# A change to a kernel

A Trainium2 kernel in Tile for eight cores. Each change is traced through the code before it is run; then its result is given, and at the end why.

## The inputs

From the reference program:

~~~python
D_MODEL = 1024
BATCH = 1
SEQ = 1024
DEPTH = 1
NSA_HEADS = 8
NSA_KV_GROUPS = 2
NSA_GROUP = NSA_HEADS // NSA_KV_GROUPS
NSA_HEAD_DIM = 64
ROPE_DIM = NSA_HEAD_DIM // 4
ROPE_THETA = 500000.0
CMP_BLOCK = 32
CMP_STRIDE = 16
CMP_HIDDEN = 256
SLC_BLOCK = 64
SLC_TOPK = 16
WINDOW = 512
Q_BLOCK = 128
RET_HEADS = 4
RET_QK_DIM = 128
RET_V_DIM = 256
RET_CHUNK = 128
RET_ROPE_THETA = 10000.0
D_FF = 2816
CONV_WIDTH = 3
EPS = 1e-6
NEG = -1e30
NSA_Q_W = NSA_HEADS * NSA_HEAD_DIM
NSA_KV_W = NSA_KV_GROUPS * NSA_HEAD_DIM
RET_QK_W = RET_HEADS * RET_QK_DIM
RET_V_W = RET_HEADS * RET_V_DIM
IN_SPLITS = (NSA_Q_W, 6 * NSA_KV_W, 3 * NSA_HEADS, RET_QK_W, RET_QK_W, RET_V_W, RET_V_W, 2 * D_MODEL)
IN_PROJ_W = sum(IN_SPLITS)
kernel_name = 'hybrid_nsa_retention_convffn'
_drawn_inputs = setup_float32
def setup_float32(seed: int = 0) -> dict:
    key = jax.random.key(0)
    ks = jax.random.split(key, 20)
    f32 = jnp.float32
    L = DEPTH
    def nrm(k, shape, fan_in):
        return jax.random.normal(k, shape, f32) * (fan_in ** -0.5)
    def gain(k, shape):
        return 1.0 + 0.02 * jax.random.normal(k, shape, f32)
    return {
        'x': jax.random.normal(ks[0], (BATCH, SEQ, D_MODEL), f32),
        'norm_mix_w': gain(ks[1], (L, D_MODEL)),
        'w_in': nrm(ks[2], (L, D_MODEL, IN_PROJ_W), D_MODEL),
        'cmp_pe_k': 0.02 * jax.random.normal(ks[3], (L, CMP_BLOCK, NSA_HEAD_DIM), f32),
        'cmp_w1_k': nrm(ks[4], (L, CMP_BLOCK * NSA_HEAD_DIM, CMP_HIDDEN), CMP_BLOCK * NSA_HEAD_DIM),
        'cmp_w2_k': nrm(ks[5], (L, CMP_HIDDEN, NSA_HEAD_DIM), CMP_HIDDEN),
        'cmp_pe_v': 0.02 * jax.random.normal(ks[6], (L, CMP_BLOCK, NSA_HEAD_DIM), f32),
        'cmp_w1_v': nrm(ks[7], (L, CMP_BLOCK * NSA_HEAD_DIM, CMP_HIDDEN), CMP_BLOCK * NSA_HEAD_DIM),
        'cmp_w2_v': nrm(ks[8], (L, CMP_HIDDEN, NSA_HEAD_DIM), CMP_HIDDEN),
        'w_nsa_branch': nrm(ks[9], (L, NSA_Q_W, D_MODEL), NSA_Q_W),
        'ret_gn_w': gain(ks[10], (L, RET_HEADS, RET_V_DIM)),
        'w_ret_branch': nrm(ks[11], (L, RET_V_W, D_MODEL), RET_V_W),
        'w_mix_out': nrm(ks[12], (L, D_MODEL, D_MODEL), D_MODEL),
        'norm_ffn_w': gain(ks[13], (L, D_MODEL)),
        'w_ffn_up': nrm(ks[14], (L, D_MODEL, 2 * D_FF), D_MODEL),
        'ffn_conv_w': nrm(ks[15], (L, CONV_WIDTH, 2 * D_FF), CONV_WIDTH),
        'ffn_conv_b': 0.01 * jax.random.normal(ks[16], (L, 2 * D_FF), f32),
        'w_ffn_down': nrm(ks[17], (L, D_FF, D_MODEL), D_FF),
        'norm_final_w': gain(ks[18], (D_MODEL,)),
    }
def setup_float32(seed=0):
    import zlib
    import numpy as np
    out = dict(_drawn_inputs(seed))
    spreads = {}
    factors = {'norm_mix_w': 3.577,
     'cmp_pe_k': 64.0,
     'cmp_pe_v': 64.0,
     'ret_gn_w': 8.0,
     'norm_ffn_w': 11.746,
     'ffn_conv_b': 24.031,
     'norm_final_w': 8.435}
    for name, (base, spread) in spreads.items():
        noise = np.random.default_rng([zlib.crc32(name.encode()), seed]).standard_normal(out[name].shape)
        drawn = base * np.exp(spread * noise) if base else spread * noise
        out[name] = jnp.asarray(drawn.astype(out[name].dtype))
    for name, factor in factors.items():
        out[name] = (out[name] * factor).astype(out[name].dtype)
    return out
def setup_inputs():
    return {k: jnp.asarray(v).astype(jnp.bfloat16) for k, v in setup_float32(0).items()}
~~~

## The kernel

This version passes the check below.

~~~python
import numpy as np
import ml_dtypes
from contextlib import ExitStack
import concourse.bass as bass
import concourse.tile as tile
from concourse import mybir
BF = mybir.dt.bfloat16
F32 = mybir.dt.float32
ACT = mybir.ActivationFunctionType
ALU = mybir.AluOpType
AX = mybir.AxisListType
NPBF = ml_dtypes.bfloat16
S = 1024
EPS = 1e-6
NEG = -1e30
FF = 352
GROUPS = [list(range(8))]
def input_shard_spec():
    q = ("core_b", "hbm")
    return {
        "cmp_w1_k": (None, None, q),
        "cmp_w1_v": (None, None, q),
        "cmp_w2_k": (None, q, None),
        "cmp_w2_v": (None, q, None),
    }
def _rope(dim, theta):
    half = dim // 2
    inv = np.power(np.float32(theta), -np.arange(half, dtype=np.float32) / half)
    ang = np.arange(S, dtype=np.float32)[:, None] * inv[None, :].astype(np.float32)
    return np.cos(ang).astype(np.float64), np.sin(ang).astype(np.float64)
def _tables():
    ident = np.eye(128)
    p = np.arange(128)
    diag = np.where(p[None, :] > p[:, None], NEG, 0.0)
    far = np.where(p[None, :] <= p[:, None], NEG, 0.0)
    swap_r = np.zeros((128, 128))
    for d in range(64):
        swap_r[d + 64, d] = -1.0
        swap_r[d, d + 64] = 1.0
    causal01 = (p[None, :] >= p[:, None]).astype(np.float64)
    t = np.arange(S)
    c = np.arange(128)
    cmp_ok = (16 * c[None, :] + 31 <= t[:, None]) & (c[None, :] < 63)
    cmp_bias = np.where(cmp_ok, 0.0, NEG)
    cmp_tc = cmp_bias[:, 0:64].reshape(8, 128, 64).transpose(1, 0, 2).reshape(128, 512)
    masks = np.concatenate([diag, diag.T, far, far.T, swap_r, causal01, cmp_tc], axis=1)
    cn, sn = _rope(16, 500000.0)
    rope_n = np.concatenate([cn, cn, -sn, sn], axis=1).reshape(8, 128, 32).transpose(1, 0, 2)
    cr, sr = _rope(128, 10000.0)
    cr = np.concatenate([cr.T, cr.T], 0)
    sr = np.concatenate([sr.T, sr.T], 0)
    ret = np.zeros((4, 4, 128, S))
    for h in range(4):
        lg = np.log1p(-np.exp2(-5.0 - h))
        qd = np.exp(lg * t)[None, :]
        kd = np.exp(-lg * t)[None, :] * (128.0 ** -0.5)
        ret[h, 0], ret[h, 1] = cr * qd, sr * qd
        ret[h, 2], ret[h, 3] = cr * kd, sr * kd
    pick = np.zeros((3, 64, S))
    for b in range(3):
        pick[b, b] = 1.0
    valid0 = (p >= 31).astype(np.float32)[:, None]
    return dict(
        ident=ident.astype(NPBF), masks=masks.astype(NPBF), cmp_ct=cmp_bias.T.astype(NPBF).copy(),
        rope_n=rope_n.astype(np.float32).copy(), ret=ret.reshape(4, 4 * 128, S).astype(NPBF),
        valid0=valid0, pick=pick.astype(NPBF),
    )
def kernel(tc, ins, outs):
    nc = tc.nc
    T = {k: nc.inline_tensor(v, name="tab_" + k) for k, v in _tables().items()}
    x = ins["x"][0]
    w_in = ins["w_in"][0].rearrange("(k p) c -> p k c", p=128)
    out = outs[0][0]
    pid = nc.sync.snap(nc.sync.partition_id())
    grp = nc.sync.snap(pid // 4)
    rh = nc.sync.snap(pid // 2)
    vpid = nc.vector.snap(nc.vector.partition_id())
    vg4 = nc.vector.snap((vpid // 4) * 4)
    vg = nc.vector.snap(vpid // 4)
    vp2 = nc.vector.snap((vpid // 2) * 2)
    mm = nc.tensor.matmul
    V, A, PE = nc.vector, nc.scalar, nc.tensor
    D = nc.sync.dma_start
    DA = nc.scalar.dma_start
    K = tc.keep_in_program_order
    def KD(**k):
        return K(D(**k))
    def KA(**k):
        return K(DA(**k))
    es = ExitStack()
    with tc.manual_schedule(engines={mybir.EngineType.PE}), es:
        W = es.enter_context(tc.sbuf_pool(name="W", bufs=1))
        psA = es.enter_context(tc.psum_pool(name="psA", bufs=4))
        psB = es.enter_context(tc.psum_pool(name="psB", bufs=1))
        psC = es.enter_context(tc.psum_pool(name="psC", bufs=2))
        psD = es.enter_context(tc.psum_pool(name="psD", bufs=1))
        def bank(shape=(128, 512), dt=F32):
            return psA.tile(list(shape), dt, name="bank", tag="bank")
        def fbank(shape=(128, 512), dt=F32):
            return psB.tile(list(shape), dt, name="fbank", tag="fbank")
        def cbank(shape=(128, 512), dt=F32):
            return psC.tile(list(shape), dt, name="cbank", tag="cbank")
        def dbank(shape=(128, 512), dt=F32):
            return psD.tile(list(shape), dt, name="dbank", tag="dbank")
        def exchange(dst, src, pat, how):
            with tc.collective(replica_groups=GROUPS, shared_outs=[dst], sems=1) as cc:
                (recv,) = cc.sems
                inc = cc.remote_dma_broadcast_einops(dst, src, remote_sem=recv, **{how: pat})
                cc.wait_inc(recv, inc, acquire=[dst])
        def allgather(dst, src):
            exchange(dst, src, "R p f -> S p R f", "repeat")
        def gather(pairs):
            with tc.collective(replica_groups=GROUPS, shared_outs=[d for d, _ in pairs], sems=len(pairs)) as cc:
                incs = [cc.remote_dma_broadcast_einops(d, s_, remote_sem=sem, repeat="R p f -> S p R f") for (d, s_), sem in zip(pairs, cc.sems)]
                for (d, _), sem, inc in zip(pairs, cc.sems, incs):
                    cc.wait_inc(sem, inc, acquire=[d])
        def wt(shape, name, dt=BF, pool=None, **k):
            return (pool or W).tile(list(shape), dt, name=name, **k)
        ident = wt([128, 128], "ident")
        msk = wt([128, 6 * 128 + 512], "msk")
        m_diag, m_diagT, m_far, m_farT, swap_r, causal01 = (msk[:, z * 128:(z + 1) * 128] for z in range(6))
        cmp_tc = msk[:, 768:1280].rearrange("p (i c) -> p i c", c=64)
        wret = wt([128, 8, 1024], "wret", tag="wret")
        wnsa = wt([128, 4, 1024], "wnsa")
        wmix = wt([128, 8, 1024], "wmix")
        orT = wt([128, 8, 128], "orT")
        hTa = wt([128, 8, 4, 128], "hTa", tag="bigA")
        hTb = wt([128, 8, 4, 128], "hTb", tag="bigB")
        xT = wt([128, 8, 128], "xT")
        ones_bf = wt([128, 128], "ones_bf")
        cvec = wt([8, FF], "cvec")
        nvec = wt([8, 128], "nvec")
        cvT = wt([128, 3, 8], "cvT", F32)
        wnf = wt([128, 8], "wnf", F32)
        V.memset(ones_bf[:], 1.0)
        cneg = wt([128, 8], "cneg", F32)
        V.memset(cneg[:], -0.5)
        epsb = wt([128, 1], "epsb", F32)
        V.memset(epsb[:], EPS)
        early, half = ExitStack(), ExitStack()
        S1 = half.enter_context(tc.sbuf_pool(name="S1", bufs=1))
        X = half.enter_context(tc.sbuf_pool(name="X", bufs=3))
        E = early.enter_context(tc.sbuf_pool(name="E", bufs=1))
        xt = wt([128, 1024], "xt", pool=E)
        wnm = wt([128, 1024], "wnm", pool=E)
        wkv = wt([128, 8, 768], "wkv", pool=E)
        wq3 = wt([128, 8, 196], "wq3", pool=E)
        tabq = wt([128, 8, 32], "tabq", F32, pool=E)
        tabk = wt([128, 1, 32], "tabk", F32, pool=E)
        wqr = wt([128, 8, 128], "wqr", pool=E)
        wkr = wt([128, 8, 128], "wkr", pool=E)
        tabr = wt([128, 4, S], "tabr", pool=E)
        wgr = wt([128, 8, 128], "wgr", pool=S1)
        wgm = wt([128, 8, 256], "wgm", pool=S1)
        w1 = wt([128, 32, 128], "w1", pool=S1)
        w2 = wt([128, 128], "w2", pool=S1)
        pe2 = wt([32, 128], "pe2", pool=S1)
        peT = wt([128, 32], "peT", pool=S1)
        gnwb = wt([128, 128], "gnwb", pool=S1)
        valid0 = wt([128, 1], "valid0", F32, pool=S1)
        cmp_ct = wt([128, S], "cmp_ct", pool=S1)
        def wslice(dst, off, n):
            KD(out=dst, in_=w_in[:, :, bass.ds(off, n)])
        KD(out=xt[:], in_=x[bass.ds(pid * 128, 128), :])
        DA(out=ident[:], in_=T["ident"][:, :])
        KD(out=wnm[:], in_=ins["norm_mix_w"][0:1, :].to_broadcast([128, 1024]))
        for k in range(0, 8, 4):
            KD(out=wkv[:, k:k + 4], in_=w_in[:, k:k + 4, 512:1280])
        KD(out=tabk[:], in_=T["rope_n"][:, bass.ds(pid, 1), :])
        ssq = wt([128, 1], "ssq", F32)
        xn = wt([128, 1024], "xn", pool=E)
        junk = wt([128, 1024], "junk", pool=E)
        A.activation(out=junk[:], in_=xt[:], func=ACT.Square, accum_out=ssq[:])
        V.tensor_scalar(out=ssq[:], in0=ssq[:], scalar1=1.0 / 1024, scalar2=EPS, op0=ALU.mult, op1=ALU.add)
        nc.gpsimd.tensor_tensor(out=ssq[:], in0=ssq[:], in1=cneg[:, 0:1], op=ALU.pow)
        V.scalar_tensor_tensor(out=xn[:], in0=xt[:], scalar=ssq[:], in1=wnm[:], op0=ALU.mult, op1=ALU.mult)
        hs = [wt([128, 4, 128], f"hs{z}", pool=E) for z in range(2)]
        for z in range(2):
            tp = bank((128, 4, 128), BF)
            for k in range(4):
                PE.transpose(tp[:, k, :], xn[:, (z * 4 + k) * 128:(z * 4 + k + 1) * 128], ident[:])
            if z:
                A.copy(out=hs[z][:], in_=tp[:])
            else:
                V.tensor_copy(out=hs[z][:], in_=tp[:])
        flat = "p r k t -> p r (k t)"
        gather([(hTa[:].rearrange(flat), hs[0][:].rearrange("p k t -> p (k t)")),
                (hTb[:].rearrange(flat), hs[1][:].rearrange("p k t -> p (k t)"))])
        def hT(k, c):
            return (hTa, hTb)[k // 4][:, c * 4:(c + 1) * 4, k % 4, :]
        def hTt(k, i):
            return (hTa, hTb)[k // 4][:, i, k % 4, :]
        V.memset(w1[:], 0.0)
        V.memset(w2[:], 0.0)
        gate = wt([1, 8], "gate")
        KD(out=gate[0:1, 0:1], in_=hTa[0:1, 7, 0, 0:1])
        wslice(wq3[:, :, 0:64], pid * 64, 64)
        wslice(wq3[:, :, 64:192], pid * 128 + 2328, 128)
        with nc.allow_non_contiguous_dma(reason="three gate columns"):
            wslice(wq3[:, :, 192:195], pid * 3 + 1280, 3)
        KD(out=tabq[:], in_=T["rope_n"][:, :, :])
        wslice(wqr[:], rh * 128 + 1304, 128)
        KD(out=pe2[:, 0:64], in_=ins["cmp_pe_k"][0])
        KD(out=pe2[:, 64:128], in_=ins["cmp_pe_v"][0])
        for n, nm in enumerate("kv"):
            o = n * 64
            KD(out=w1[o:o + 64, :, o:o + 64], in_=ins["cmp_w1_" + nm][0].rearrange("(l d) h -> d l h", d=64))
            KD(out=w2[o:o + 64, o:o + 64], in_=ins["cmp_w2_" + nm][0])
        wslice(wkr[:], rh * 128 + 1816, 128)
        KD(out=msk[:], in_=T["masks"][:, :])
        for z in range(2):
            KD(out=tabr[:, z * 2:z * 2 + 2, :], in_=T["ret"][bass.ds(rh, 1), z * 256:(z + 1) * 256, :].rearrange("o (a p) s -> p (o a) s", p=128))
        wslice(wgr[:], pid * 128 + 3352, 128)
        KD(out=cmp_ct[:], in_=T["cmp_ct"][:, :])
        KD(out=valid0[:], in_=T["valid0"][:, :])
        KD(out=gnwb[:], in_=ins["ret_gn_w"][0].rearrange("h e -> (h e)")[None, bass.ds(pid * 128, 128)].to_broadcast([128, 128]))
        wslice(wgm[:], pid * 256 + 4376, 256)
        def rope16(buf, tab, shape):
            t1 = X.tile(list(shape) + [16], F32, name="rp1", bufs=2)
            t2 = X.tile(list(shape) + [16], F32, name="rp2", bufs=2)
            V.tensor_tensor(out=t1[:], in0=buf[..., 0:16], in1=tab[0], op=ALU.mult)
            V.tensor_tensor(out=t2[..., 0:8], in0=buf[..., 8:16], in1=tab[1], op=ALU.mult)
            V.tensor_tensor(out=t2[..., 8:16], in0=buf[..., 0:8], in1=tab[2], op=ALU.mult)
            V.tensor_tensor(out=buf[..., 0:16], in0=t1[:], in1=t2[:], op=ALU.add)
        kvs = wt([128, 2, 4, 64], "kvs", pool=E)
        snd = wt([128, 2, 3, 128], "snd", pool=E)
        pk0, pk1 = bank(), bank()
        for c, p in ((0, pk0), (1, pk1)):
            for k in range(8):
                mm(p[:, 0:384], lhsT=hs[k // 4][:, k % 4, :], rhs=wkv[:, k, c * 384:(c + 1) * 384], start=(k == 0), stop=(k == 7))
        p0 = pk0[:, 0:384].rearrange("p (s g d) -> p g s d", g=2, d=64)
        p1 = pk1[:, 0:384].rearrange("p (s g d) -> p g s d", g=2, d=64)
        V.tensor_copy(out=kvs[:, :, 0, :], in_=p0[:, :, 2, :])
        V.tensor_copy(out=kvs[:, :, 1, :], in_=p1[:, :, 1, :])
        A.copy(out=kvs[:, :, 2:4, :], in_=p0[:, :, 0:2, :])
        A.copy(out=snd[:, :, 2, 0:64], in_=p1[:, :, 0, :])
        A.copy(out=snd[:, :, 2, 64:128], in_=p1[:, :, 2, :])
        for z in range(2):
            tp = bank((128, 4, 128), BF)
            for k in range(4):
                PE.transpose(tp[:, k, :], xt[:, (z * 4 + k) * 128:(z * 4 + k + 1) * 128], ident[:])
            A.copy(out=xT[:, z * 4:z * 4 + 4, :], in_=tp[:])
        tb = tabk[:].rearrange("p o (g f) -> p o g f", g=1)
        rope16(kvs[:, :, 0:2, :], [tb[..., a:b].to_broadcast([128, 2, 2, b - a]) for a, b in ((0, 16), (16, 24), (24, 32))], (128, 2, 2))
        tp = cbank((128, 2, 2, 128), BF)
        for g in range(2):
            for a in (1, 0):
                PE.transpose(tp[:, g, a, :], kvs[:, g, 2 * a:2 * a + 2, :].rearrange("p s d -> p (s d)"), ident[:])
        V.tensor_copy(out=snd[:, :, 0:2, :], in_=tp[:])
        kvall = wt([128, 8, 2, 3, 128], "kvall", pool=S1)
        allgather(kvall[:].rearrange("p r g a t -> p r (g a t)"), snd[:].rearrange("p g a t -> p (g a t)"))
        qraw = wt([128, 8, 64], "qraw", pool=S1)
        vr = wt([128, 8, 128], "vr", pool=S1)
        gt = wt([128, 8, 3], "gt", F32, pool=S1)
        for i in range(0, 8, 2):
            p = bank((128, 2, 256))
            for u in range(2):
                for k in range(8):
                    mm(p[:, u, 0:195], lhsT=hTt(k, i + u), rhs=wq3[:, k, 0:195], start=(k == 0), stop=(k == 7))
            A.copy(out=qraw[:, i:i + 2, :], in_=p[:, :, 0:64])
            V.tensor_copy(out=vr[:, i:i + 2, :], in_=p[:, :, 64:192])
            A.activation(out=gt[:, i:i + 2, :], in_=p[:, :, 192:195], func=ACT.Tanh, scale=0.5)
        rope16(qraw[:], [tabq[:, :, a:b] for a, b in ((0, 16), (16, 24), (24, 32))], (128, 8))
        qr = wt([128, S], "qr", pool=S1)
        kr = wt([128, S], "kr", pool=S1)
        def ret_rope(raw, dst, ti, cs):
            p2 = bank()
            mm(p2[:], lhsT=swap_r, rhs=raw[:], start=True, stop=True)
            t1 = X.tile([128, 512], BF, name="t1")
            t2 = X.tile([128, 512], BF, name="t2")
            V.tensor_tensor(out=t1[:], in0=p2[:], in1=tabr[:, ti + 1, cs], op=ALU.mult)
            V.tensor_tensor(out=t2[:], in0=raw[:], in1=tabr[:, ti, cs], op=ALU.mult)
            V.tensor_tensor(out=dst[:, cs], in0=t1[:], in1=t2[:], op=ALU.add)
        def ret_proj():
            pend = []
            for n, (w, dst, ti, c) in enumerate(((wqr, qr, 0, 0), (wkr, kr, 2, 0), (wqr, qr, 0, 1), (wkr, kr, 2, 1))):
                p = (fbank, dbank)[n % 2]()
                for k in range(8):
                    mm(p[:], lhsT=w[:, k, :], rhs=hT(k, c), start=(k == 0), stop=(k == 7))
                    if k == 3 and pend:
                        ret_rope(*pend.pop())
                    yield
                raw = X.tile([128, 512], BF, name="raw")
                A.copy(out=raw[:], in_=p[:])
                pend.append((raw, dst, ti, slice(c * 512, (c + 1) * 512)))
            yield
            ret_rope(*pend.pop())
            while True:
                yield
        qz = wt([128, S], "qz", pool=S1)
        qa = wt([128, S], "qa", pool=S1)
        V.memset(qz[64:128, :], 0.0)
        V.memset(qa[64:128, :], 0.0)
        for c in range(2):
            tp = cbank((64, 4, 128), BF)
            for z in range(4):
                PE.transpose(tp[:, z, :], qraw[:, c * 4 + z, :], ident[:])
            V.tensor_copy(out=qz[0:64, c * 512:(c + 1) * 512], in_=tp[:].rearrange("p a t -> p (a t)"))
            A.copy(out=qa[0:64, c * 512:(c + 1) * 512], in_=tp[:].rearrange("p a t -> p (a t)"))
        ks = wt([128, 4, 256], "ks", pool=S1)
        kw = wt([128, 4, 256], "kw", pool=S1)
        kc = wt([128, 128], "kc", pool=S1)
        cmpT = wt([128, S], "cmpT", pool=S1)
        vsw = wt([128, 8, 2, 65], "vsw", pool=S1)
        vc = wt([128, 65], "vc", pool=S1)
        V.memset(vc[:], 0.0)
        V.memset(vc[:, 64:65], 2.0)
        V.memset(vsw[:, :, :, 64:65], 2.0)
        V.memset(kc[:], 0.0)
        KD(out=ks[64:128], in_=T["pick"][1].rearrange("p (r t) -> p r t", r=4))
        KD(out=kw[64:128], in_=T["pick"][2].rearrange("p (r t) -> p r t", r=4))
        KD(out=kc[64:128, :], in_=T["pick"][0, :, 0:128])
        def pick(a, rows=slice(0, 128)):
            return kvall[rows, :, bass.ds(vg, 1), a, :].rearrange("p r g t -> p (r g) t")
        V.tensor_copy(out=cmpT[:].rearrange("p (r t) -> p r t", r=8), in_=pick(1))
        V.tensor_copy(out=ks[0:64].rearrange("p a (r t) -> p (a r) t", t=128), in_=pick(0, slice(0, 64)))
        V.tensor_copy(out=kw[0:64].rearrange("p a (r t) -> p (a r) t", t=128), in_=pick(0, slice(64, 128)))
        V.tensor_copy(out=vsw[:, :, :, 0:64], in_=pick(2).rearrange("p r (b d) -> p r b d", b=2))
        ksf = ks[:].rearrange("p r t -> p (r t)")
        kwf = kw[:].rearrange("p r t -> p (r t)")
        rp = ret_proj()
        def step(g, n=1):
            for _ in range(n):
                next(g)
        def weave_more():
            step(rp, 12)
        tp = cbank((128, 32), BF)
        PE.transpose(tp[:], pe2[:], ident[0:32, 0:32])
        V.tensor_copy(out=peT[:], in_=tp[:])
        ph = cbank((128, 64))
        for l in range(32):
            mm(ph[:, 0:63], lhsT=w1[:, l, :], rhs=cmpT[:, l:l + 62 * 16 + 1:16], start=(l == 0), stop=(l == 31), skip_group_check=True)
        for l in range(32):
            mm(ph[:, 63:64], lhsT=w1[:, l, :], rhs=peT[:, l:l + 1], start=(l == 0), stop=(l == 31), skip_group_check=True)
        hb = wt([128, 64], "hb", F32, pool=S1)
        g1 = wt([128, 64], "cg1", F32, pool=S1)
        g2 = wt([128, 64], "cg2", F32, pool=S1)
        hid = wt([128, 64], "hid", pool=S1)
        V.tensor_copy(out=g1[:], in_=ph[:])
        V.tensor_scalar(out=hb[:], in0=g1[:], scalar1=g1[:, 63:64], scalar2=None, op0=ALU.add)
        V.tensor_tensor(out=g1[:], in0=hb[:], in1=hb[:], op=ALU.mult)
        V.tensor_scalar(out=g1[:], in0=g1[:], scalar1=0.044715, scalar2=1.0, op0=ALU.mult, op1=ALU.add)
        V.tensor_tensor(out=g1[:], in0=g1[:], in1=hb[:], op=ALU.mult)
        A.activation(out=g2[:], in_=g1[:], func=ACT.Tanh, scale=0.7978845608028654)
        V.tensor_scalar(out=hb[:], in0=hb[:], scalar1=0.5, scalar2=None, op0=ALU.mult)
        V.scalar_tensor_tensor(out=hid[:], in0=g2[:], scalar=1.0, in1=hb[:], op0=ALU.add, op1=ALU.mult)
        weave_more()
        pc = cbank((128, 64))
        mm(pc[:], lhsT=w2[:], rhs=hid[:], start=True, stop=True)
        csend = wt([128, 64], "csend", F32, pool=S1)
        call = wt([128, 8, 64], "call", F32, pool=S1)
        V.tensor_copy(out=csend[:], in_=pc[:])
        allgather(call[:], csend[:])
        def loads():
            for k in range(0, 8, 2):
                KA(out=wret[:, k:k + 2], in_=ins["w_ret_branch"][0].rearrange("(k p) c -> p k c", p=128)[:, k:k + 2, :])
                yield
            for k in range(0, 4, 2):
                KA(out=wnsa[:, k:k + 2], in_=ins["w_nsa_branch"][0].rearrange("(k p) c -> p k c", p=128)[:, k:k + 2, :])
                yield
            for k in range(0, 8, 2):
                KA(out=wmix[:, k:k + 2], in_=ins["w_mix_out"][0].rearrange("(k p) c -> p k c", p=128)[:, k:k + 2, :])
                yield
            while True:
                yield
        ld = loads()
        grs = wt([128, 8, 128], "grs", pool=S1)
        gms = wt([128, 2, 8, 128], "gms", pool=S1)
        def filler():
            for h in range(2):
                p = fbank((128, 4, 128))
                for z in range(4):
                    for k in range(8):
                        mm(p[:, z, :], lhsT=hTt(k, h * 4 + z), rhs=wgr[:, k, :], start=(k == 0), stop=(k == 7))
                        if k % 4 == 3:
                            yield
                th = X.tile([128, 4, 128], BF, name="th", bufs=2)
                A.activation(out=th[:], in_=p[:], func=ACT.Tanh, scale=0.5)
                g1 = X.tile([128, 4, 128], BF, name="g1", bufs=2)
                V.scalar_tensor_tensor(out=g1[:], in0=th[:], scalar=1.0, in1=p[:], op0=ALU.add, op1=ALU.mult)
                V.tensor_tensor(out=grs[:, h * 4:h * 4 + 4, :], in0=g1[:], in1=gnwb[:].rearrange("p (o f) -> p o f", o=1).to_broadcast([128, 4, 128]), op=ALU.mult)
            for g in range(2):
                for c in range(2):
                    p = fbank()
                    for k in range(8):
                        mm(p[:], lhsT=wgm[:, k, g * 128:(g + 1) * 128], rhs=hT(k, c), start=(k == 0), stop=(k == 7))
                        yield
                    A.activation(out=gms[:, g, c * 4:c * 4 + 4, :], in_=p[:].rearrange("p (s t) -> p s t", t=128), func=ACT.Tanh, scale=0.5)
            while True:
                yield
        fl_ = [filler()]
        def fill(n=1):
            for _ in range(n):
                next(fl_[0])
        mx = wt([128, 8, 3, 2], "mx", F32, pool=S1)
        nmx = wt([128, 8, 67], "nmx", pool=S1)
        mx1 = wt([128, 8, 3], "mx1", F32, pool=S1)
        V.memset(mx[:], -3.0e38)
        V.memset(nmx[:], 0.0)
        def s1(i):
            q = qz[:, i * 128:(i + 1) * 128]
            jobs = []
            for b, key in ((1, ksf), (2, kwf)):
                blocks = list(range(0 if b == 1 else max(0, i - 4), i + 1))
                for n, a in enumerate(range(0, len(blocks), 4)):
                    bl = blocks[a:a + 4]
                    if b == 2 and len(blocks) == 5:
                        bl = blocks[0:3] if n == 0 else blocks[3:5]
                    def job(bl=bl, b=b, key=key, n=n):
                        p = bank()
                        wdt = 128 * len(bl)
                        masks = [(bi, m_diag) for bi in range(len(bl)) if bl[bi] == i]
                        if b == 2 and i - 4 in bl:
                            masks.append((bl.index(i - 4), m_far))
                        mm(p[:, 0:wdt], lhsT=q, rhs=key[:, bl[0] * 128:bl[0] * 128 + wdt], start=True, stop=not masks)
                        for z, (bi, m_) in enumerate(masks):
                            mm(p[:, bi * 128:(bi + 1) * 128], lhsT=ident[:], rhs=m_, start=False, stop=(z == len(masks) - 1))
                        V.reduce_max(out=mx[:, i, b, n:n + 1], in_=p[:, 0:wdt], axis=AX.X)
                    jobs.append(job)
            return jobs
        def s1c(i):
            q = qz[:, i * 128:(i + 1) * 128]
            p = cbank((128, 64))
            mm(p[:], lhsT=q, rhs=kc[:, 0:64], start=True, stop=False)
            mm(p[:], lhsT=ident[:], rhs=cmp_tc[:, i, :], start=False, stop=True)
            V.reduce_max(out=mx[:, i, 0, 0:1], in_=p[:], axis=AX.X)
        def put_max(h0):
            V.tensor_reduce(out=mx1[:, h0:h0 + 4, :], in_=mx[:, h0:h0 + 4], axis=AX.X, op=ALU.max)
            V.tensor_scalar(out=nmx[:, h0:h0 + 4, 64:67], in0=mx1[:, h0:h0 + 4, :], scalar1=-1.0, scalar2=None, op0=ALU.mult)
            p = cbank((67, 512))
            for z in range(4):
                mm(p[:, z * 128:(z + 1) * 128], lhsT=nmx[:, h0 + z, :], rhs=ident[:], start=True, stop=True)
            V.tensor_copy(out=qa[64:67, h0 * 128:h0 * 128 + 512], in_=p[64:67, :])
        def s2(c):
            jobs = []
            for j in range(8):
                for b, key, P in ((1, ksf, Ps), (2, kwf, Pw)):
                    lo = max(c * 512, j * 128)
                    hi = min((c + 1) * 512, S if b == 1 else j * 128 + 640)
                    if lo >= hi:
                        continue
                    def job(b=b, key=key, P=P, j=j, lo=lo, hi=hi):
                        p = bank()
                        masks = []
                        if lo == j * 128:
                            masks.append((0, m_diagT))
                        if b == 2 and (j + 4) * 128 >= lo and (j + 5) * 128 <= hi:
                            masks.append(((j + 4) * 128 - lo, m_farT))
                        mm(p[:, 0:hi - lo], lhsT=key[:, j * 128:(j + 1) * 128], rhs=qa[:, lo:hi], start=True, stop=not masks)
                        for z, (o, m_) in enumerate(masks):
                            mm(p[:, o:o + 128], lhsT=ident[:], rhs=m_, start=False, stop=(z == len(masks) - 1))
                        A.activation(out=P[j][:, lo - j * 128:hi - j * 128], in_=p[:, 0:hi - lo], func=ACT.Exp, scale=0.125)
                    jobs.append(job)
            def jobc():
                p = bank()
                mm(p[:], lhsT=kc[:], rhs=qa[:, c * 512:(c + 1) * 512], start=True, stop=False)
                mm(p[:], lhsT=ident[:], rhs=cmp_ct[:, c * 512:(c + 1) * 512], start=False, stop=True)
                A.activation(out=Pc[:, c * 512:(c + 1) * 512], in_=p[:], func=ACT.Exp, scale=0.125)
            jobs.append(jobc)
            return jobs
        oas = wt([128, 8, 64], "oas", pool=S1)
        rec = wt([128, 8, 3], "rec", F32, pool=S1)
        coef = wt([128, 8, 3], "coef", F32, pool=S1)
        def pv(i):
            p = cbank((128, 3, 65))
            for b, P, lo in ((1, Ps, 0), (2, Pw, max(0, i - 4))):
                for j in range(lo, i + 1):
                    mm(p[:, b, :], lhsT=P[j][:, (i - j) * 128:(i - j + 1) * 128], rhs=vsw[:, j, b - 1, :], start=(j == lo), stop=(j == i))
            mm(p[:, 0, :], lhsT=Pc[:, i * 128:(i + 1) * 128], rhs=vc[:], start=True, stop=True)
            V.reciprocal(out=rec[:, i, :], in_=p[:, :, 64])
            V.scalar_tensor_tensor(out=coef[:, i, :], in0=gt[:, i, :], scalar=1.0, in1=rec[:, i, :], op0=ALU.add, op1=ALU.mult)
            if i == 0:
                V.tensor_tensor(out=coef[:, 0, 0:1], in0=coef[:, 0, 0:1], in1=valid0[:], op=ALU.mult)
            oa = X.tile([128, 64], F32, name="oa")
            V.tensor_scalar(out=oa[:], in0=p[:, 0, 0:64], scalar1=coef[:, i, 0:1], scalar2=None, op0=ALU.mult)
            V.scalar_tensor_tensor(out=oa[:], in0=p[:, 1, 0:64], scalar=coef[:, i, 1:2], in1=oa[:], op0=ALU.mult, op1=ALU.add)
            V.scalar_tensor_tensor(out=oas[:, i, :], in0=p[:, 2, 0:64], scalar=coef[:, i, 2:3], in1=oa[:], op0=ALU.mult, op1=ALU.add)
        oret = wt([128, 8, 128], "oret", F32, pool=S1)
        st6 = wt([128, 8, 6], "st6", F32, pool=S1)
        stats = wt([128, 8, 2], "stats", F32, pool=S1)
        state = dbank((128, 128))
        scs, krts, sbfs = {}, {}, {}
        def retention():
            for n in range(9):
                if n < 8:
                    ns = slice(n * 128, (n + 1) * 128)
                    p = bank((128, 128))
                    mm(p[:], lhsT=kr[:, ns], rhs=qr[:, ns], start=True, stop=True)
                    scs[n] = X.tile([128, 128], BF, name="sc")
                    V.tensor_tensor(out=scs[n][:], in0=p[:], in1=causal01, op=ALU.mult)
                    if n < 7:
                        pk = cbank((128, 128), BF)
                        PE.transpose(pk[:], kr[:, ns], ident[:])
                        krts[n] = X.tile([128, 128], BF, name="krt")
                        A.copy(out=krts[n][:], in_=pk[:])
                yield
                if n:
                    m = n - 1
                    ms = slice(m * 128, (m + 1) * 128)
                    po = bank((128, 128))
                    mm(po[:], lhsT=scs[m][:], rhs=vr[:, m, :], start=True, stop=(m == 0))
                    if m < 7:
                        mm(state[:], lhsT=krts[m][:], rhs=vr[:, m, :], start=(m == 0), stop=(m == 6), skip_group_check=True)
                    if m:
                        mm(po[:], lhsT=qr[:, ms], rhs=sbfs[m][:], start=False, stop=True)
                    if m < 7:
                        sbfs[m + 1] = X.tile([128, 128], BF, name="sbf")
                        A.copy(out=sbfs[m + 1][:], in_=state[:])
                    yield
                    V.bn_stats(out=st6[:, m, :], in_=po[:])
                    A.copy(out=oret[:, m, :], in_=po[:])
                    V.bn_aggr(out=stats[:, m, :], in_=st6[:, m, :])
            while True:
                yield
        jobs = [j for i in range(8) for j in s1(i)]
        for z, job in enumerate(jobs):
            job()
            step(rp, 1 if z < 22 else 2)
        step(rp, 4)
        early.close()
        L = half.enter_context(tc.sbuf_pool(name="L", bufs=1, reuse_waits="tile"))
        Ps = [wt([128, S - 128 * j], f"Ps{j}", pool=L) for j in range(8)]
        Pw = [wt([128, min(640, S - 128 * j)], f"Pw{j}", pool=L) for j in range(8)]
        Pc = wt([128, S], "Pc", pool=L)
        cs_ = wt([128, 64], "cs_", pool=S1)
        with nc.allow_low_precision(reason="bf16 operand of the next matmul"):
            V.tensor_reduce(out=cs_[:], in_=call[:, bass.ds(vg4, 4), :].rearrange("p r c -> p c r"), axis=AX.X, op=ALU.add)
        V.tensor_copy(out=kc[0:64, 0:63], in_=cs_[0:64, 0:63])
        tp = cbank((64, 128), BF)
        PE.transpose(tp[:], cs_[:], ident[:])
        V.tensor_copy(out=vc[0:63, 0:64], in_=tp[0:63, 64:128])
        for i in range(8):
            s1c(i)
            fill(1)
            if i == 3:
                put_max(0)
        put_max(4)
        rt = retention()
        jobs = s2(0) + s2(1)
        for z, job in enumerate(jobs):
            job()
            step(rt, 1)
            if z % 3 == 2:
                next(ld)
        step(rt, 20)
        stall = wt([128, 8, 16], "stall", F32, pool=S1)
        allgather(stall[:], stats[:].rearrange("p a b -> p (a b)"))
        for i in range(8):
            pv(i)
            fill(3)
            next(ld)
        oax = wt([128, 8, 64], "oax")
        exchange(oax[:], oas[:], "R p S f -> S p R f", "rearrange")
        mean = wt([128, 8], "mean", F32, pool=S1)
        var = wt([128, 8], "var", F32, pool=S1)
        dif = wt([128, 8], "dif", F32, pool=S1)
        st2 = wt([128, 2, 8, 2], "st2", F32, pool=S1)
        V.tensor_copy(out=st2[:].rearrange("p r a b -> p r (a b)"), in_=stall[:, bass.ds(vp2, 2), :])
        V.tensor_tensor(out=mean[:], in0=st2[:, 0, :, 0], in1=st2[:, 1, :, 0], op=ALU.add)
        V.tensor_scalar(out=mean[:], in0=mean[:], scalar1=0.5, scalar2=None, op0=ALU.mult)
        V.tensor_tensor(out=dif[:], in0=st2[:, 0, :, 0], in1=st2[:, 1, :, 0], op=ALU.subtract)
        V.tensor_tensor(out=dif[:], in0=dif[:], in1=dif[:], op=ALU.mult)
        V.tensor_tensor(out=var[:], in0=st2[:, 0, :, 1], in1=st2[:, 1, :, 1], op=ALU.add)
        V.tensor_scalar(out=var[:], in0=var[:], scalar1=0.5, scalar2=EPS, op0=ALU.mult, op1=ALU.add)
        V.scalar_tensor_tensor(out=var[:], in0=dif[:], scalar=0.25, in1=var[:], op0=ALU.mult, op1=ALU.add)
        nc.gpsimd.tensor_tensor(out=var[:], in0=var[:], in1=cneg[:], op=ALU.pow)
        V.tensor_scalar(out=var[:], in0=var[:], scalar1=0.5, scalar2=None, op0=ALU.mult)
        ors = wt([128, 8, 128], "ors", pool=L)
        fill(16)
        for i in range(8):
            on = X.tile([128, 128], BF, name="on")
            V.tensor_scalar(out=on[:], in0=oret[:, i, :], scalar1=mean[:, i:i + 1], scalar2=var[:, i:i + 1], op0=ALU.subtract, op1=ALU.mult)
            V.tensor_tensor(out=ors[:, i, :], in0=on[:], in1=grs[:, i, :], op=ALU.mult)
        orx = wt([128, 8, 128], "orx")
        exchange(orx[:], ors[:], "R p S f -> S p R f", "rearrange")
        fill(60)
        gm = wt([128, 8, 2, 128], "gm")
        exchange(gm[:], gms[:], "R p g S f -> S p R g f", "rearrange")
        gmf = gm[:].rearrange("p r g t -> p (r g) t")
        for _ in range(12):
            next(ld)
        oaT = wt([128, 4, 128], "oaT")
        tp = cbank((128, 4, 128), BF)
        oaf = oax[:].rearrange("p r f -> p (r f)")
        for k in range(4):
            PE.transpose(tp[:, k, :], oaf[:, k * 128:(k + 1) * 128], ident[:])
        V.tensor_copy(out=oaT[:], in_=tp[:])
        for z in range(2):
            tp = cbank((128, 4, 128), BF)
            for k in range(4):
                PE.transpose(tp[:, k, :], orx[:, z * 4 + k, :], ident[:])
            V.tensor_copy(out=orT[:, z * 4:z * 4 + 4, :], in_=tp[:])
        pas, pbs = [], []
        for z in range(2):
            pa = bank((128, 4, 128))
            for c in range(4):
                c0 = (z * 4 + c) * 128
                for k in range(4):
                    mm(pa[:, c, :], lhsT=wnsa[:, k, c0:c0 + 128], rhs=oaT[:, k, :], start=(k == 0), stop=(k == 3))
            pas.append(pa)
        for z in range(2):
            pb = bank((128, 4, 128))
            for c in range(4):
                c0 = (z * 4 + c) * 128
                for k in range(8):
                    mm(pb[:, c, :], lhsT=wret[:, k, c0:c0 + 128], rhs=orT[:, k, :], start=(k == 0), stop=(k == 7))
            pbs.append(pb)
        half.close()
        S2 = es.enter_context(tc.sbuf_pool(name="S2", bufs=1, reuse_waits="tile"))
        X = es.enter_context(tc.sbuf_pool(name="X2", bufs=3, reuse_waits="tile"))
        wup = wt([128, 8, 2, FF], "wup", pool=S2)
        up_src = ins["w_ffn_up"][0].rearrange("(k p) (g c) -> p k g c", p=128, g=2)
        for k in range(0, 8, 4):
            for g in range(2):
                KD(out=wup[:, k:k + 4, g], in_=up_src[:, k:k + 4, g, bass.ds(pid * FF, FF)])
        KD(out=cvec[0:6, :], in_=ins["ffn_conv_w"][0].rearrange("j (g c) -> (j g) c", g=2)[:, bass.ds(pid * FF, FF)])
        KD(out=cvec[6:8, :], in_=ins["ffn_conv_b"][0].rearrange("(g c) -> g c", g=2)[:, bass.ds(pid * FF, FF)])
        KD(out=nvec[:], in_=ins["norm_ffn_w"][0].rearrange("(k p) -> k p", p=128))
        wfin = wt([128, 1024], "wfin", pool=S2)
        wdn = [wt([128, 8, 1024], f"wdn{j}", pool=S2) for j in range(3)]
        dn_src = ins["w_ffn_down"][0].rearrange("(r q) c -> q r c", q=FF)
        def load_down(j):
            n = min(128, FF - j * 128)
            for r in range(0, 8, 2):
                KD(out=wdn[j][0:n, r:r + 2, :], in_=dn_src[j * 128:j * 128 + n, r:r + 2, :])
        load_down(0)
        tp = cbank((128, 4, 8), BF)
        for a in range(3):
            n = min(128, FF - a * 128)
            PE.transpose(tp[0:n, a, :], cvec[:, a * 128:a * 128 + n], ident[0:8, 0:8])
        PE.transpose(tp[:, 3, :], nvec[:], ident[0:8, 0:8])
        V.tensor_copy(out=cvT[:, 0:2], in_=tp[:, 0:2])
        V.tensor_copy(out=cvT[0:96, 2], in_=tp[0:96, 2])
        V.tensor_copy(out=wnf[:], in_=tp[:, 3])
        mT = wt([128, 8, 128], "mT", pool=S2)
        for z in range(2):
            ma = X.tile([128, 4, 128], F32, name="ma", bufs=2)
            mb = X.tile([128, 4, 128], F32, name="mb", bufs=2)
            V.scalar_tensor_tensor(out=ma[:], in0=gmf[:, z * 4:z * 4 + 4, :], scalar=1.0, in1=pas[z][:], op0=ALU.add, op1=ALU.mult)
            V.scalar_tensor_tensor(out=mb[:], in0=gmf[:, 8 + z * 4:12 + z * 4, :], scalar=1.0, in1=pbs[z][:], op0=ALU.add, op1=ALU.mult)
            V.tensor_tensor(out=mT[:, z * 4:z * 4 + 4, :], in0=ma[:], in1=mb[:], op=ALU.add)
        x1 = wt([128, 8, 128], "x1", pool=S2)
        x1w = wt([128, 8, 128], "x1w", pool=S2)
        x1all = [wt([128, 8, 4, 128], f"x1all{z}", tag=("bigA", "bigB")[z]) for z in range(2)]
        pss = dbank((128, 128))
        sqs = []
        def add_sq(z):
            for c in range(2):
                k = z * 2 + c
                mm(pss[:], lhsT=ones_bf[:], rhs=sqs[z][:, c, :], start=(k == 0), stop=(k == 7), skip_group_check=True)
        pairs = []
        for z in range(4):
            p = bank((128, 2, 128))
            for c in range(2):
                c0 = (z * 2 + c) * 128
                for k in range(8):
                    mm(p[:, c, :], lhsT=wmix[:, k, c0:c0 + 128], rhs=mT[:, k, :], start=(k == 0), stop=(k == 7))
            x1f = X.tile([128, 2, 128], F32, name="x1f", bufs=2)
            x1q = X.tile([128, 2, 128], BF, name="x1q", bufs=4)
            V.scalar_tensor_tensor(out=x1f[:], in0=p[:], scalar=0.5, in1=xT[:, z * 2:z * 2 + 2, :], op0=ALU.mult, op1=ALU.add)
            for c in range(2):
                V.tensor_scalar(out=x1w[:, z * 2 + c, :], in0=x1f[:, c, :], scalar1=wnf[:, z * 2 + c:z * 2 + c + 1], scalar2=None, op0=ALU.mult)
            A.activation(out=x1q[:], in_=x1f[:], func=ACT.Square)
            A.copy(out=x1[:, z * 2:z * 2 + 2, :], in_=x1f[:])
            sqs.append(x1q)
            if z:
                add_sq(z - 1)
            pairs.append((x1all[z // 2][:, :, (z % 2) * 2:(z % 2) * 2 + 2, :].rearrange("p r k t -> p r (k t)"), x1w[:, z * 2:z * 2 + 2, :].rearrange("p k t -> p (k t)")))
        add_sq(3)
        rs = wt([128, 128], "rs", F32, pool=S2)
        rsall = wt([128, 8, 128], "rsall", F32, pool=S2)
        V.tensor_scalar(out=rs[:], in0=pss[:], scalar1=1.0 / 1024, scalar2=EPS, op0=ALU.mult, op1=ALU.add)
        V.reciprocal(out=rs[:], in_=rs[:])
        A.activation(out=rs[:], in_=rs[:], func=ACT.Sqrt)
        gather(pairs + [(rsall[:], rs[:])])
        KD(out=gate[0:1, 1:2], in_=x1all[1][0:1, 7, 0, 0:1])
        load_down(1)
        load_down(2)
        KD(out=wfin[:], in_=ins["norm_final_w"][None, :].to_broadcast([128, 1024]))
        act = [wt([128, 8, 128], f"act{j}", pool=S2) for j in range(3)]
        actx = [wt([128, 8, 128], f"actx{j}", pool=S2) for j in range(3)]
        for j in range(3):
            n = min(128, FF - j * 128)
            cvs = []
            for g in range(2):
                u = X.tile([128, 1026], BF, name="u", bufs=2)
                V.memset(u[:, 0:2], 0.0)
                pp = [bank(), bank()]
                for z in range(2):
                    if j == 0:
                        for k in range(z * 4, z * 4 + 4):
                            for c in range(2):
                                mm(pp[c][0:n], lhsT=wup[:, k, g, j * 128:j * 128 + n], rhs=x1all[k // 4][:, c * 4:c * 4 + 4, k % 4, :], start=(k == 0), stop=(k == 7))
                    else:
                        c = z
                        for k in range(8):
                            mm(pp[c][0:n], lhsT=wup[:, k, g, j * 128:j * 128 + n], rhs=x1all[k // 4][:, c * 4:c * 4 + 4, k % 4, :], start=(k == 0), stop=(k == 7))
                for c in range(2):
                    V.tensor_tensor(out=u[0:n, 2 + c * 512:514 + c * 512], in0=pp[c][0:n], in1=rsall[0:n, c * 4:c * 4 + 4, :].rearrange("p r t -> p (r t)"), op=ALU.mult)
                t = X.tile([128, S], F32, name="t", bufs=2)
                A.activation(out=t[0:n], in_=u[0:n, 2:1026], func=ACT.Identity, scale=cvT[0:n, j, 4 + g:5 + g], bias=cvT[0:n, j, 6 + g:7 + g])
                V.scalar_tensor_tensor(out=t[0:n], in0=u[0:n, 1:1025], scalar=cvT[0:n, j, 2 + g:3 + g], in1=t[0:n], op0=ALU.mult, op1=ALU.add)
                V.scalar_tensor_tensor(out=t[0:n], in0=u[0:n, 0:1024], scalar=cvT[0:n, j, g:g + 1], in1=t[0:n], op0=ALU.mult, op1=ALU.add)
                cvs.append(t)
            sg = X.tile([128, S], BF, name="sg", bufs=1)
            A.activation(out=sg[0:n], in_=cvs[0][0:n], func=ACT.Silu)
            V.tensor_tensor(out=act[j][0:n].rearrange("p r t -> p (r t)"), in0=sg[0:n], in1=cvs[1][0:n], op=ALU.mult)
            exchange(actx[j][0:n], act[j][0:n], "R p S f -> S p R f", "rearrange")
        po = [fbank(), dbank()]
        for n in range(2):
            for k in range(4):
                mm(po[n][:, k * 128:(k + 1) * 128], lhsT=x1[:, n * 4 + k, :], rhs=ident[:], start=(k == 0), stop=False, skip_group_check=True)
        for j in range(3):
            m = min(128, FF - j * 128)
            for r in range(8):
                for n in range(2):
                    mm(po[n][:], lhsT=actx[j][0:m, r, :], rhs=wdn[j][0:m, r, n * 512:(n + 1) * 512], start=False, stop=(j == 2 and r == 7), skip_group_check=True)
        fs = wt([128, 2], "fs", F32, pool=S2)
        fr = wt([128, 1], "fr", F32, pool=S2)
        fo = wt([128, 1024], "fo", pool=S2)
        fall = wt([128, 8, 1024], "fall", tag="wret")
        for n in range(2):
            junk2 = X.tile([128, 512], BF, name="junk2", bufs=1)
            A.activation(out=junk2[:], in_=po[n][:], func=ACT.Square, accum_out=fs[:, n:n + 1])
        V.tensor_tensor(out=fr[:], in0=fs[:, 0:1], in1=fs[:, 1:2], op=ALU.add)
        V.tensor_scalar(out=fr[:], in0=fr[:], scalar1=1.0 / 1024, scalar2=EPS, op0=ALU.mult, op1=ALU.add)
        nc.gpsimd.tensor_tensor(out=fr[:], in0=fr[:], in1=cneg[:, 0:1], op=ALU.pow)
        for n in range(2):
            V.scalar_tensor_tensor(out=fo[:, n * 512:(n + 1) * 512], in0=po[n][:], scalar=fr[:], in1=wfin[:, n * 512:(n + 1) * 512], op0=ALU.mult, op1=ALU.mult)
        allgather(fall[:], fo[:])
        D(out=out.rearrange("(r p) f -> p r f", p=128), in_=fall[:])
~~~

## The check

Each version is built for the chip and then run in the instruction-level simulator with its race detector on. The run must end, and the outputs must be finite and agree with the reference within bounds. A version can fail by a data race, a semaphore race, a deadlock, NaN or inf, wrong values, a read of memory that it has not written, or a refusal by the build. The simulator fills memory that was never written with NaN and refuses most reads of bytes that still belong to an earlier tile. Tile gives a tile its slot at its first write; tiles of one tag take their slots in the order in which the code first writes them, while other ready work may be reordered; a deadlock over slots is found when the kernel is built.

## Change 1, to the kernel above

~~~diff
--- before.py
+++ after.py
@@ -4,6 +4,8 @@
 import concourse.bass as bass
 import concourse.tile as tile
 from concourse import mybir
+from concourse.kernels.custom_comms.operand import get_peer_info
+from concourse.libnrt import ArmIdentity
 BF = mybir.dt.bfloat16
 F32 = mybir.dt.float32
 ACT = mybir.ActivationFunctionType
@@ -65,6 +67,11 @@
         rope_n=rope_n.astype(np.float32).copy(), ret=ret.reshape(4, 4 * 128, S).astype(NPBF),
         valid0=valid0, pick=pick.astype(NPBF),
     )
+def _peer(arm, rank):
+    want = arm.logical - arm.logical % 8 + rank
+    node = arm.node_id_4
+    dst = next(a for a in (ArmIdentity(node * 128 + k, n=256) for k in range(128)) if a.logical == want)
+    return get_peer_info(arm.pa, dst.pa), get_peer_info(dst.pa, arm.pa)
 def kernel(tc, ins, outs):
     nc = tc.nc
     T = {k: nc.inline_tensor(v, name="tab_" + k) for k, v in _tables().items()}
@@ -167,6 +174,10 @@
         for k in range(0, 8, 4):
             KD(out=wkv[:, k:k + 4], in_=w_in[:, k:k + 4, 512:1280])
         KD(out=tabk[:], in_=T["rope_n"][:, bass.ds(pid, 1), :])
+        wslice(wq3[:, :, 0:64], pid * 64, 64)
+        wslice(wq3[:, :, 64:192], pid * 128 + 2328, 128)
+        with nc.allow_non_contiguous_dma(reason="three gate columns"):
+            wslice(wq3[:, :, 192:195], pid * 3 + 1280, 3)
         ssq = wt([128, 1], "ssq", F32)
         xn = wt([128, 1024], "xn", pool=E)
         junk = wt([128, 1024], "junk", pool=E)
@@ -194,27 +205,24 @@
         V.memset(w2[:], 0.0)
         gate = wt([1, 8], "gate")
         KD(out=gate[0:1, 0:1], in_=hTa[0:1, 7, 0, 0:1])
-        wslice(wq3[:, :, 0:64], pid * 64, 64)
-        wslice(wq3[:, :, 64:192], pid * 128 + 2328, 128)
-        with nc.allow_non_contiguous_dma(reason="three gate columns"):
-            wslice(wq3[:, :, 192:195], pid * 3 + 1280, 3)
         KD(out=tabq[:], in_=T["rope_n"][:, :, :])
         wslice(wqr[:], rh * 128 + 1304, 128)
+        KD(out=gate[0:1, 2:3], in_=hTb[0:1, 7, 0, 0:1])
         KD(out=pe2[:, 0:64], in_=ins["cmp_pe_k"][0])
         KD(out=pe2[:, 64:128], in_=ins["cmp_pe_v"][0])
         for n, nm in enumerate("kv"):
             o = n * 64
             KD(out=w1[o:o + 64, :, o:o + 64], in_=ins["cmp_w1_" + nm][0].rearrange("(l d) h -> d l h", d=64))
             KD(out=w2[o:o + 64, o:o + 64], in_=ins["cmp_w2_" + nm][0])
+        KD(out=msk[:], in_=T["masks"][:, :])
         wslice(wkr[:], rh * 128 + 1816, 128)
-        KD(out=msk[:], in_=T["masks"][:, :])
         for z in range(2):
             KD(out=tabr[:, z * 2:z * 2 + 2, :], in_=T["ret"][bass.ds(rh, 1), z * 256:(z + 1) * 256, :].rearrange("o (a p) s -> p (o a) s", p=128))
         wslice(wgr[:], pid * 128 + 3352, 128)
+        wslice(wgm[:], pid * 256 + 4376, 256)
+        KD(out=gnwb[:], in_=ins["ret_gn_w"][0].rearrange("h e -> (h e)")[None, bass.ds(pid * 128, 128)].to_broadcast([128, 128]))
         KD(out=cmp_ct[:], in_=T["cmp_ct"][:, :])
         KD(out=valid0[:], in_=T["valid0"][:, :])
-        KD(out=gnwb[:], in_=ins["ret_gn_w"][0].rearrange("h e -> (h e)")[None, bass.ds(pid * 128, 128)].to_broadcast([128, 128]))
-        wslice(wgm[:], pid * 256 + 4376, 256)
         def rope16(buf, tab, shape):
             t1 = X.tile(list(shape) + [16], F32, name="rp1", bufs=2)
             t2 = X.tile(list(shape) + [16], F32, name="rp2", bufs=2)
@@ -274,7 +282,7 @@
         def ret_proj():
             pend = []
             for n, (w, dst, ti, c) in enumerate(((wqr, qr, 0, 0), (wkr, kr, 2, 0), (wqr, qr, 0, 1), (wkr, kr, 2, 1))):
-                p = (fbank, dbank)[n % 2]()
+                p = dbank()
                 for k in range(8):
                     mm(p[:], lhsT=w[:, k, :], rhs=hT(k, c), start=(k == 0), stop=(k == 7))
                     if k == 3 and pend:
@@ -381,7 +389,7 @@
                 V.tensor_tensor(out=grs[:, h * 4:h * 4 + 4, :], in0=g1[:], in1=gnwb[:].rearrange("p (o f) -> p o f", o=1).to_broadcast([128, 4, 128]), op=ALU.mult)
             for g in range(2):
                 for c in range(2):
-                    p = fbank()
+                    p = (fbank, dbank)[c * g]()
                     for k in range(8):
                         mm(p[:], lhsT=wgm[:, k, g * 128:(g + 1) * 128], rhs=hT(k, c), start=(k == 0), stop=(k == 7))
                         yield
@@ -492,7 +500,7 @@
                         pk = cbank((128, 128), BF)
                         PE.transpose(pk[:], kr[:, ns], ident[:])
                         krts[n] = X.tile([128, 128], BF, name="krt")
-                        A.copy(out=krts[n][:], in_=pk[:])
+                        V.tensor_copy(out=krts[n][:], in_=pk[:])
                 yield
                 if n:
                     m = n - 1
@@ -505,7 +513,7 @@
                         mm(po[:], lhsT=qr[:, ms], rhs=sbfs[m][:], start=False, stop=True)
                     if m < 7:
                         sbfs[m + 1] = X.tile([128, 128], BF, name="sbf")
-                        A.copy(out=sbfs[m + 1][:], in_=state[:])
+                        V.tensor_copy(out=sbfs[m + 1][:], in_=state[:])
                     yield
                     V.bn_stats(out=st6[:, m, :], in_=po[:])
                     A.copy(out=oret[:, m, :], in_=po[:])
@@ -516,6 +524,8 @@
         for z, job in enumerate(jobs):
             job()
             step(rp, 1 if z < 22 else 2)
+            if z >= 6:
+                fill(1)
         step(rp, 4)
         early.close()
         L = half.enter_context(tc.sbuf_pool(name="L", bufs=1, reuse_waits="tile"))
@@ -547,7 +557,7 @@
         allgather(stall[:], stats[:].rearrange("p a b -> p (a b)"))
         for i in range(8):
             pv(i)
-            fill(3)
+            fill(2)
             next(ld)
         oax = wt([128, 8, 64], "oax")
         exchange(oax[:], oas[:], "R p S f -> S p R f", "rearrange")
@@ -623,7 +633,6 @@
             n = min(128, FF - j * 128)
             for r in range(0, 8, 2):
                 KD(out=wdn[j][0:n, r:r + 2, :], in_=dn_src[j * 128:j * 128 + n, r:r + 2, :])
-        load_down(0)
         tp = cbank((128, 4, 8), BF)
         for a in range(3):
             n = min(128, FF - a * 128)
@@ -674,6 +683,7 @@
         A.activation(out=rs[:], in_=rs[:], func=ACT.Sqrt)
         gather(pairs + [(rsall[:], rs[:])])
         KD(out=gate[0:1, 1:2], in_=x1all[1][0:1, 7, 0, 0:1])
+        load_down(0)
         load_down(1)
         load_down(2)
         KD(out=wfin[:], in_=ins["norm_final_w"][None, :].to_broadcast([128, 1024]))
@@ -727,5 +737,13 @@
         nc.gpsimd.tensor_tensor(out=fr[:], in0=fr[:], in1=cneg[:, 0:1], op=ALU.pow)
         for n in range(2):
             V.scalar_tensor_tensor(out=fo[:, n * 512:(n + 1) * 512], in0=po[n][:], scalar=fr[:], in1=wfin[:, n * 512:(n + 1) * 512], op0=ALU.mult, op1=ALU.mult)
-        allgather(fall[:], fo[:])
+        with tc.collective(replica_groups=GROUPS, shared_outs=[fall[:]], sems=1) as cc:
+            (recv,) = cc.sems
+            for arm in tc.SwitchCoreId([mybir.EngineType.Pool], n=256):
+                rank = arm.logical % 8
+                to, _ = _peer(arm, 0)
+                cc.remote_dma(fall[:, rank, :], fo[:], remote_sem=recv, pid=to.peer_pid, routing_id=to.peer_routing_id, dma_engine_mask=to.peer_dma_mask)
+                if rank == 0:
+                    total = sum(bin(_peer(arm, r)[1].peer_dma_mask).count("1") for r in range(8))
+                    cc.wait_inc(recv, total, acquire=[fall[:]])
         D(out=out.rearrange("(r p) f -> p r f", p=128), in_=fall[:])
~~~

### Trace

1. Hunks in order.
 - Two imports and a helper `_peer`, which finds a rank's identity and returns peer information in both directions.
 - The three `wq3` slices move ahead of the first `gather`, on the sync queue.
 - New `gate[0:1, 2:3]` load from `hTb`; `msk` goes before `wkr`; `wgm` and `gnwb` go earlier.
 - `ret_proj` uses only `dbank` (psD, one slot).
 - `filler` takes `(fbank, dbank)[c * g]()`, so only g=1, c=1 uses psD.
 - Copies of `krts` and `sbfs` move from ScalarE to VectorE.
 - `fill(1)` is added for z >= 6 in the s1 loop; `fill(3)` becomes `fill(2)` in the pv loop.
 - `load_down(0)` moves behind the `x1all` gate.
 - The last `allgather(fall[:], fo[:])` becomes a switch over core identities with one `remote_dma` per core, aimed at rank 0.

2. `wq3` loads. Do they read anything not yet present? `wslice` reads only `w_in` and `pid`, both defined above, and writes the E tile `wq3`, created above. Columns 0:64, 64:192 and 192:195 are filled; the reader takes `rhs=wq3[:, k, 0:195]`. Column 195 stays unwritten and unread, so this closes.

3. New gate. `gate` is [1, 8] and index 2 is inside it. `hTb[0:1, 7, 0, 0:1]` is in the shape [128, 8, 4, 128]. The bytes come from `gather`, whose `cc.wait_inc(sem, inc, acquire=[d])` covers `hTb`. Could the kept order of sync loads form a cycle? The gather needs `hs`, which needs `xt`, `wnm`, `ident`; all are issued before either gate. `wkv` and `tabk` also precede it. Nothing that the gather awaits lies behind the gate.

4. Reordered loads `msk`, `wkr`, `wgm`, `gnwb`, `cmp_ct`, `valid0`. Each has its own tile and the same source, and all stand before their first readers in the code. These close together.

5. psD in `ret_proj`. Four tiles share one slot. Tile n is filled by eight matmuls; on the next resume `A.copy(out=raw[:], in_=p[:])` drains it, and only then is tile n+1 written. PE order is matmuls of n, then matmuls of n+1 waiting on the copy; the copy waits on the former. Count of steps: 12 from `weave_more`, 22 + 4 in the loop (24 jobs: 2 each for i<4, 4 each for i>=4), then 4, which is 42. The generator needs 34 resumes to run its last `ret_rope`. It finishes before `early.close()` frees `tabr`, `wqr` and `wkr`.

6. Filler counts. Each h gives 4 x 2 = 8 yields, so calls 1–16 are for `grs`. Each (g, c) gives 8: 17–24, 25–32, 33–40, and 41–48 for (1, 1). New calls: z=6..23 gives 18, the s1c loop reaches 26, pv adds 2 x 8 to reach 42, `fill(16)` reaches 58. The h=0 drain is at call 9, h=1 at call 17, and the last `gms` activation at call 49, inside `fill(16)`. `grs` is therefore written before `ors` reads it, and `gms` before its exchange.

7. Does the psD tile of (1, 1) collide with `state`? Call 41 falls in pv(7): pv(i) makes calls 27+2i and 28+2i. `state` is first written in retention at n=1. Retention has 1 + 16 = 17 yields; s2 gives 9 + 17 = 26 jobs with one step each, then `step(rt, 20)`. The last write and last copy of `state` are at m=6, well before pv. First writes on psD run ret_proj's four, `state`, filler (1, 1), `pss`, then `po[1]`. No later tile is required by an earlier one's reader, so no slot cycle appears.

8. psB now belongs to the filler alone until `po[0]`. In the s1 loop it runs beside ret_proj without sharing a slot. Its X tags `th` and `g1` have two slots, with readers issued at once. `wgr`, `wgm`, `gnwb` and `grs` are S1 tiles, so `early.close()` does not free them.

9. VectorE copies. `pk` is bf16 PSUM to bf16 SBUF, `state` is fp32 PSUM to bf16 SBUF. The Trainium skill's PSUM page lets VectorE read PSUM at any dtype, and SBUF output has no narrow-write limit. The next `mm(state[:], ...)` is a tracked write after that read, so the engines are kept apart on the bank. This closes.

10. `load_down(0)`. Tile `wdn[0]` is created above; its first reader is the final down projection. The gate before it waits on the x1 gather, whose producers need `wmix`, `mT`, `wnf` and `xT`, none loaded after it. Order closes.

11. The last collective. `fo[:]` is [128, 1024] and `fall[:, rank, :]` is [128, 1024]. In each arm `to, _ = _peer(arm, 0)` chooses the destination, whatever the sender's rank. Rank 0 sends itself slot 0, rank 3 sends rank 0 its slot 3, rank 7 its slot 7. So rank 0's `fall` gets eight slots; it waits for `total`, the sum of engine bits over eight incoming paths, with `acquire=[fall[:]]`. Sender and waiter take the mask for the same direction, r to 0. How `remote_dma` counts its increments is not printed.

12. What writes `fall` on ranks 1 to 7? No arm has any other destination; the removed `allgather` used a broadcast to all of `S`. The wait and its acquire sit under `if rank == 0:`. On those cores no slot of `fall` is written at all.

13. Does anything on those cores read it? `D(out=out.rearrange("(r p) f -> p r f", p=128), in_=fall[:])` stands outside the switch and the rank test. Every core executes it, reading all [128, 8, 1024].

14. What do those bytes hold? `fall = wt([128, 8, 1024], "fall", tag="wret")` shares one slot with `wret`, which the `KA` loads filled and the branch matmuls read. On ranks 1–7 they are still the old weights: written, finite, but belonging to an earlier tile. By the check, such a read is refused. If ownership passed unnoticed, seven copies of the output would hold weights. Whether those copies are compared is not printed.

15. Weighing. Loads, slots, filler counts and engine moves close. The open fault is the unconditional output DMA on ranks 1–7 reading `fall`, which only rank 0 receives; it needs no unlucky schedule. The expected first failure is a refused read of another tile's bytes, with wrong values second. A pass remains possible if only rank 0's output counts and the other cores' reads go unjudged.

Verdict before the run: it reads memory that it has not written, or goes out of bounds (chance of passing: 35 in 100).

### Result

The version read memory that it had not written, or went out of bounds.

~~~text
concourse.bass_interp.WorkerFailure: Worker process crashed during simulation: 2 (exit code 1), 4 (exit code 1), 6 (exit code 1), 7 (exit code 1)
Worker 2 raised RuntimeError: Attempt to read data for sbuf tensor fall_1829 (id: 213) accessed memory that's potentially conflicting with
- wret_117 (line 125, id: 8)
(The other workers' errors are in this exception's `raised`, and on stderr.)
~~~

## Trying a fix

Steps 12 to 14 found this. Worker 2 reads `fall_1829` (id 213) in the unconditional output DMA, but every arm sends only to rank 0, so the shared slot still belongs to `wret_117` (line 125, id 8). Workers 4, 6 and 7 crash too; their texts are not shown.

~~~diff
--- before.py
+++ after.py
@@ -738,12 +738,4 @@
         for n in range(2):
             V.scalar_tensor_tensor(out=fo[:, n * 512:(n + 1) * 512], in0=po[n][:], scalar=fr[:], in1=wfin[:, n * 512:(n + 1) * 512], op0=ALU.mult, op1=ALU.mult)
-        with tc.collective(replica_groups=GROUPS, shared_outs=[fall[:]], sems=1) as cc:
-            (recv,) = cc.sems
-            for arm in tc.SwitchCoreId([mybir.EngineType.Pool], n=256):
-                rank = arm.logical % 8
-                to, _ = _peer(arm, 0)
-                cc.remote_dma(fall[:, rank, :], fo[:], remote_sem=recv, pid=to.peer_pid, routing_id=to.peer_routing_id, dma_engine_mask=to.peer_dma_mask)
-                if rank == 0:
-                    total = sum(bin(_peer(arm, r)[1].peer_dma_mask).count("1") for r in range(8))
-                    cc.wait_inc(recv, total, acquire=[fall[:]])
+        allgather(fall[:], fo[:])
         D(out=out.rearrange("(r p) f -> p r f", p=128), in_=fall[:])
~~~

The broadcast fills all eight slots of `fall` on every core, and its acquire makes the output DMA wait, so no core reads `wret` bytes. Only the rank-0-only send goes; the moved loads, bank choices, filler counts and VectorE copies stay. The gather form ran in the passing version and adds no memory. What remains is a fault that the crash hid, such as a race or wrong values from the other hunks, which the trace closed; a pass is likely. Chance of passing: 90 in 100.

The patched version passed the check.

The pass confirms the cause: with every core receiving all eight blocks, the output DMA reads only delivered bytes, a cure on the chip too, though the patched version was not run there. It gives up the rank-0-only send and leaves `_peer` and the two added imports unused. The kept hunks passed together, none proven alone.

## Why change 1 failed

The deciding rule is the check's: most reads of bytes that still belong to an earlier tile are refused, and the output DMA's read is one of them. An announced count supplies no data; it only makes later accesses wait. Before the change, `allgather(fall[:], fo[:])` wrote all eight blocks on every core. On a chip (not run) the failing code would make seven cores store old weights to `out`; whether the judged copy is among them is not printed.

The trace in hindsight. Steps 11 to 14 decided it, and the run bears them out: one destination, no write on the other ranks, an unconditional output DMA, and a slot shared with `wret`.

The counts recompute: 24 s1 jobs, 42 resumes of `ret_proj` against 34 needed, filler calls 18, 26, 42 and 58, 17 retention yields, 26 s2 jobs. The steps on loads, slots and engine moves fit the pass of the patched version, which keeps those hunks.

Step 11 left the increments of `remote_dma` open, and they stay open: the patched version no longer uses that call or `total`. So does step 14's question of which output copies are judged, since every core again stores a complete result.

To carry over. When an all-to-all gather is narrowed to one receiving core, check every later read of the destination on the other cores: unless something else writes those bytes there, a read left unconditional meets what an earlier tile left in the slot, or memory never written.
